# A change to a kernel

A Trainium2 kernel in raw Bass. Each change is traced through the code before it is run; then its result is given, and at the end why.

## The inputs

From the reference program:

~~~python
D_MODEL = 1024
BATCH = 1
SEQ = 512
DEPTH = 2
DEC_BATCH = 8
DEC_SEQ = 1
PAST_LEN = 2048
PAGE_SIZE = 128
N_A = DEPTH // 2
N_B = DEPTH - N_A
PLE_DIM = 256
EPS = 1e-6
GLA_HEADS = 4
GLA_DK = D_MODEL // 2
GLA_DV = D_MODEL
GLA_HK = GLA_DK // GLA_HEADS
GLA_HV = GLA_DV // GLA_HEADS
GATE_RANK = 16
GATE_NORM = 16.0
CHUNK = 64
GLA_IN = 2 * GLA_DK + 2 * GLA_DV + GATE_RANK
SB_HEADS = 16
SB_HD = D_MODEL // SB_HEADS
SB_WIDTH = SB_HEADS * SB_HD
Q_BLOCK = 128
SB_BIAS_INIT = -8.0
kernel_name = 'yoco_gla_stickbreaking_step'
_drawn_inputs = setup_inputs
def setup_inputs(seed: int = 0) -> dict:
    key = jax.random.key(seed)
    ks = jax.random.split(key, 24)
    n_pages = PAST_LEN // PAGE_SIZE
    n_pool = (DEC_BATCH * n_pages * 5) // 4
    def nrm(k, shape, scale=1.0):
        return jax.random.normal(k, shape, jnp.float32) * scale
    perm = jax.random.permutation(ks[5], n_pool)[:DEC_BATCH * n_pages]
    page_table = perm.reshape(DEC_BATCH, n_pages).astype(jnp.int32)
    return {
        'x_prompt': nrm(ks[0], (BATCH, SEQ, D_MODEL)),
        'x_sample': nrm(ks[1], (DEC_BATCH, DEC_SEQ, D_MODEL)),
        'state_gla': nrm(ks[2], (N_A, DEC_BATCH, GLA_HEADS, GLA_HK, GLA_HV), 0.3),
        'cache_k': nrm(ks[3], (n_pool, PAGE_SIZE, SB_HEADS, SB_HD)),
        'cache_v': nrm(ks[4], (n_pool, PAGE_SIZE, SB_HEADS, SB_HD)),
        'page_table': page_table,
        'p_prompt': nrm(ks[6], (DEPTH, BATCH, SEQ, PLE_DIM)),
        'p_sample': nrm(ks[7], (DEPTH, DEC_BATCH, DEC_SEQ, PLE_DIM)),
        'g_pre': 1.0 + nrm(ks[8], (DEPTH, D_MODEL), 0.05),
        'w_ple_gate': nrm(ks[9], (DEPTH, D_MODEL, D_MODEL), D_MODEL ** -0.5),
        'w_ple_up': nrm(ks[10], (DEPTH, PLE_DIM, D_MODEL), 0.5 * PLE_DIM ** -0.5),
        'g_ple': 1.0 + nrm(ks[11], (DEPTH, D_MODEL), 0.05),
        'gla_w_in': nrm(ks[12], (N_A, D_MODEL, GLA_IN), D_MODEL ** -0.5),
        'gla_w_gk2': nrm(ks[13], (N_A, GATE_RANK, GLA_DK), GATE_RANK ** -0.5),
        'gla_b_gk': nrm(ks[14], (N_A, GLA_DK), 0.1),
        'gla_g_out': 1.0 + nrm(ks[15], (N_A, GLA_HV), 0.05),
        'gla_w_out': nrm(ks[16], (N_A, GLA_DV, D_MODEL), 0.5 * GLA_DV ** -0.5),
        'g_kv': 1.0 + nrm(ks[17], (D_MODEL,), 0.05),
        'w_kv': nrm(ks[18], (D_MODEL, 2 * SB_WIDTH), D_MODEL ** -0.5),
        'sb_w_in': nrm(ks[19], (N_B, D_MODEL, 2 * SB_WIDTH), D_MODEL ** -0.5),
        'sb_bias': SB_BIAS_INIT + nrm(ks[22], (N_B, SB_HEADS), 0.3),
        'sb_w_out': nrm(ks[20], (N_B, SB_WIDTH, D_MODEL), 0.5 * SB_WIDTH ** -0.5),
        'g_final': 1.0 + nrm(ks[21], (D_MODEL,), 0.05),
    }
def setup_inputs(seed=0):
    import zlib
    import numpy as np
    out = dict(_drawn_inputs(seed))
    spreads = {}
    factors = {'cache_k': 8.0,
     'cache_v': 7.744,
     'g_ple': 8.0,
     'gla_g_out': 4.168,
     'sb_w_in': 8.0,
     'sb_bias': 8.0,
     'sb_w_out': 7.562}
    for name, (base, spread) in spreads.items():
        noise = np.random.default_rng([zlib.crc32(name.encode()), seed]).standard_normal(out[name].shape)
        drawn = base * np.exp(spread * noise) if base else spread * noise
        out[name] = __import__('jax').numpy.asarray(drawn.astype(out[name].dtype))
    for name, factor in factors.items():
        out[name] = (out[name] * factor).astype(out[name].dtype)
    return out
~~~

## The kernel

This version passes the check below. Parts that the changes do not touch are left out, as marked.

~~~python
import concourse.bass as bass
from concourse import mybir
from contextlib import ExitStack
F32 = mybir.dt.float32
F32R = mybir.dt.float32r
BF16 = mybir.dt.bfloat16
I32 = mybir.dt.int32
ALU = mybir.AluOpType
ACT = mybir.ActivationFunctionType
AX = mybir.AxisListType
P = 128
D = 1024
KT = D // P
NP_TOK = 512
NS = 8
T = NP_TOK + NS
H2 = T // 2
TB = NP_TOK // P
PLE = 256
EPS = 1e-6
GH, HK, HV = 4, 128, 256
# ... lines 22 to 32 left out
PHASES = {}
_j = _m = 0
for _name, _n, _per in (("gk", 2, 1), ("q", 4, 1), ("k", 4, 1), ("v", 8, 1), ("g", 8, 1), ("up0", 2, 4),
                        ("wo0", 8, 1), ("ple0", 8, 1), ("q1", 8, 1), ("g1", 8, 1), ("K", 8, 1), ("V", 8, 1),
                        ("up1", 2, 4), ("wo1", 8, 1), ("ple1", 8, 1)):
    PHASES[_name] = (_j, _n, _m)
# ... lines 39 to 41 left out
WITH_SAMPLES = ("g1", "K", "V", "up1", "wo1", "ple1")
# ... lines 43 to 45 left out
S_STAGES = (("qk", 8), ("v", 8), ("g", 8), ("wo", 8), ("up", 2), ("ple", 8), ("q1", 8))
S_BLOCKS = [(name, k) for name, n in S_STAGES for k in range(n)]
S_FIRST = {name: sum(n for _, n in S_STAGES[:i]) for i, (name, _) in enumerate(S_STAGES)}
S_DONE = {name: S_FIRST[name] + n for name, n in S_STAGES}
S_BANK = {"qk": 2, "v": 6, "g": 2, "wo": 5, "up": 6, "ple": 7, "q1": 5}
S_WIDE = S_FIRST["q1"]
NSB = len(S_BLOCKS)
PAGES_AT = {}
for _name, _c in (("v", (0, 0, 0, 1, 1, 1, 1, 1)), ("g", (1,) * 8), ("up0", (2, 2)), ("wo0", (2,) * 8), ("ple0", (2,) * 8),
                  ("q1", (3,) * 8), ("g1", (2,) * 8), ("K", (3,) * 8), ("V", (2,) * 8)):
# ... lines 56 to 59 left out
for _j in range(PHASES["up1"][0]):
    _n = min(NPAGES, _n + PAGES_AT.get(_j, 0))
    PAGES_THROUGH[_j] = _n
PAGES_THROUGH[PHASES["up1"][0] - 1] = NPAGES
# ... lines 64 to 67 left out
for _e, _s in enumerate(SLOT_OF):
# ... lines 69 to 100 left out
def query_job(b):
    if b < 2:
        return PHASES["v"][0] + 2
    return min(PHASES["up1"][0] - 1, 2 + next(j for j, n in PAGES_THROUGH.items() if n >= (b - 1) * NPG))
# ... lines 105 to 111 left out
        self.engine, self.sem, self.n = engine, sem, 0
# ... lines 113 to 120 left out
def build(nc, x_prompt, x_sample, state_gla, cache_k, cache_v, page_table, p_prompt, p_sample,
# ... lines 122 to 124 left out
    with ExitStack() as ctx:
# ... lines 126 to 138 left out
        hT = new("hT", [P, KT, T])
# ... lines 140 to 145 left out
        work = new("work", [P, 4, T])
        sqacc = new("sqacc", [P, T])
        rstd = new("rstd", [P, T])
        ident = new("ident", [P, P])
        ones = new("ones", [P, P])
# ... lines 151 to 171 left out
        xa_hi, xa_lo = new("xa_hi", [P, KT, T], F32R), new("xa_lo", [P, KT, T], F32R)
# ... lines 173 to 188 left out
        kmask = work[:, 2:4, :].rearrange("p a b -> p (a b)")[:, 0:NS * P].rearrange("p (b n) -> p b n", b=NS)
# ... lines 190 to 208 left out
        gE, gD = ([at(f"{n}{i}", [P, NP_TOK], F32, off_states + (2 * i + e) * size([P, NP_TOK])) for i in range(2)]
                  for e, n in enumerate(("gE", "gD")))
        end_gla = top[0]
        xin = at("xin", [P, TB, D], F32, off_phase)
# ... lines 213 to 215 left out
        up0T = [at(f"up0T{i}", [P, 4, NP_TOK], F32, o) for i, o in enumerate((off_phase + 2 * size([P, KT, T]), off_small))]
        oP = offA + size([P, KT, T])
        pin0 = at("pin0", [P, TB, PLE], F32, oP)
        pT_hi, pT_lo = (at(n, [P, 2, NP_TOK], F32R, oP + size([P, TB, PLE]) + i * size([P, 2, NP_TOK]))
                        for i, n in enumerate(("pT_hi", "pT_lo")))
        xb_hi, xb_lo = (at(n, [P, KT, T], F32R, offB + i * size([P, KT, T])) for i, n in enumerate(("xb_hi", "xb_lo")))
        top[0] = offA
        q1T = new("q1T", [P, KT, NP_TOK])
        K1T = new("K1T", [P, KT, T])
        assert top[0] <= off_phase
        top[0] = offB + 2 * size([P, KT, T])
        g1T = new("g1T", [P, KT, T])
# ... lines 228 to 233 left out
        up1T = at("up1T", [P, KT, T], F32, off_V1)
        pT1_hi, pT1_lo = (at(n, [P, 2, T], F32R, oP + i * size([P, 2, T])) for i, n in enumerate(("pT1_hi", "pT1_lo")))
# ... lines 236 to 247 left out
        pp = [ctx.enter_context(nc.psum_tensor(f"pp{i}", [P, 2, 512], F32)) for i in range(4)]
        bank = [pp[i // 2][:, i % 2, :] for i in range(8)]
# ... lines 250 to 254 left out
        def S(name):
            if name not in sems:
                sems[name] = ctx.enter_context(nc.semaphore(name))
            return sems[name]
        block = ctx.enter_context(nc.Block())
        def weight_pair_source(p):
            name = phase_of(2 * p)
            o = (2 * p - PHASES[name][0]) * P
            w, c0 = {"q": (gla_w_in[0], 0), "k": (gla_w_in[0], 512), "v": (gla_w_in[0], 1024),
                     "g": (gla_w_in[0], 2048), "wo0": (gla_w_out[0], 0), "ple0": (w_ple_gate[0], 0),
                     "q1": (sb_w_in[0], 0), "g1": (sb_w_in[0], D), "K": (w_kv, 0), "V": (w_kv, D),
# ... lines 266 to 276 left out
        def tokens_of(x_set):
            return T if x_set >= 3 else NP_TOK
# ... lines 279 to 295 left out
        def query_banks(b):
            return pp[3] if wide(query_job(b)) else pp[1]
        NARROW_QUERIES = sum(not wide(query_job(b)) for b in range(NS))
        @block.sync
        def _(sp):
# ... lines 301 to 317 left out
            def load_block(i):
                name, k = S_BLOCKS[i]
                w, c0 = {"qk": (gla_w_in[0], 0), "v": (gla_w_in[0], 1024), "g": (gla_w_in[0], 2048), "wo": (gla_w_out[0], 0),
                         "up": (w_ple_up[0], 0), "ple": (w_ple_gate[0], 0), "q1": (sb_w_in[0], 0)}[name]
# ... lines 322 to 365 left out
            sp.wait_ge(S("kv_ss"), 16 * 4)
# ... lines 367 to 370 left out
        def _(pool):
            own = Steps(pool, S("pool_steps"))
            own.then(nc.gpsimd.memset(ident[:], 0.0))
            nc.gpsimd.affine_select(out=ident[:], in_=ident[:], compare_op=ALU.not_equal, fill=1.0, base=0,
                                    pattern=[[-1, P]], channel_multiplier=1).then_inc(S("ident"), 1)
# ... lines 376 to 378 left out
            nc.gpsimd.memset(ones[:], 1.0)
            nc.gpsimd.memset(epsc[:], EPS)
            nc.gpsimd.memset(w_raw[:, 0, :], 0.0)
            own.wait()
            folds = fold[:].rearrange("p (g t) -> p g t", t=SW)
            for g in range(GH):
                own.did(nc.gpsimd.affine_select(out=m8[:], in_=m8[:], compare_op=ALU.not_equal, fill=1.0, base=-SW * g,
                                                pattern=[[-1, NS]], channel_multiplier=1))
                own.then(nc.gpsimd.affine_select(out=folds, in_=folds, compare_op=ALU.not_equal, fill=1.0, base=-SW * g,
                                                 pattern=[[0, GH], [-1, SW]], channel_multiplier=1))
            nc.gpsimd.affine_select(out=mb[:], in_=mb[:], compare_op=ALU.not_equal, fill=1.0, base=0,
                                    pattern=[[1, NS], [-1, SW]], channel_multiplier=0).then_inc(S("consts"), 1)
            pool.wait_ge(S("wgk_in"), 16)
            nc.gpsimd.tensor_copy(raw_pair(0)[:, :, 0:RANK], wgk[:]).then_inc(S("gk_raw"), 1)
            own.did(nc.gpsimd.memset(chmask[:], 1.0))
            own.did(nc.gpsimd.memset(attmask[:], 1.0))
            own.did(nc.gpsimd.memset(maskneg[:], NEG))
            own.wait()
            nc.gpsimd.tensor_copy(identb[:], ident[:])
            nc.gpsimd.affine_select(out=maskneg[:], in_=maskneg[:], compare_op=ALU.is_ge, fill=0.0, base=0,
                                    pattern=[[1, P]], channel_multiplier=-1)
            nc.gpsimd.memset(chmask[:, 0:NP_TOK:CH], 0.0)
# ... lines 401 to 420 stand in the diff
                        s = SLOT_OF[NSB + n]
                        pool.wait_ge(S("qb_in"), n // NPG + 1)
# ... lines 423 to 439 stand in the diff
            part = bmask.rearrange("p (h d) -> p h d", d=HD)
            own.then(nc.gpsimd.affine_select(out=part, in_=part, compare_op=ALU.not_equal, fill=1.0, base=0,
                                             pattern=[[1, SH], [0, HD]], channel_multiplier=-1))
            own.then(nc.gpsimd.affine_select(out=part, in_=part, compare_op=ALU.not_equal, fill=1.0, base=32,
                                             pattern=[[1, SH], [0, HD]], channel_multiplier=-1))
            own.then(nc.gpsimd.affine_select(out=part, in_=part, compare_op=ALU.not_equal, fill=1.0, base=64,
                                             pattern=[[1, SH], [0, HD]], channel_multiplier=-1))
            nc.gpsimd.affine_select(out=part, in_=part, compare_op=ALU.not_equal, fill=1.0, base=96,
# ... lines 448 to 455 stand in the diff
            def load_pair(p):
                if p >= NJOBS // 2:
                    return
                if p >= 2:
                    act.wait_ge(S("w_split"), 2 * (p - 1))
                src = (w_ple_up[int(phase_of(2 * p)[2])].rearrange("(k p) n -> p k n", p=P)
                       if phase_of(2 * p)[:2] == "up" else weight_pair_source(p))
                act.dma_start(raw_pair(p), src).then_inc(S(f"w_in{p % 2}"), 16)
            def split_hi(j):
                if j >= NJOBS:
                    return
                p = j // 2
                if p == 0:
                    act.wait_ge(S("gk_raw"), 1)
                else:
                    act.wait_ge(S(f"w_in{p % 2}"), 16 * ((p + 1) // 2))
                if j >= 2:
                    act.wait_ge(S("mm"), tiles_through(j - 2))
                if j == 3:
                    act.wait_ge(S("w_split"), 2)
                raw, hi, _ = split_views(j)
                nc.scalar.copy(hi, raw).then_inc(S("w_hi"), 1)
                if j % 2 == 0 and j:
                    load_pair(p + 1)
            def x_hi(n, src):
                g = x_gain(n)
                if g is None:
                    nc.scalar.copy(x_parts(n)[0], src).then_inc(S("x_hi"), 1)
                else:
# ... lines 485 to 494 stand in the diff
                    nc.scalar.activation(halves(rstd[:]), pp[3][:, :, 0:H2], ACT.Sqrt,
                                         bias=epsc[:], scale=1.0 / D).then_inc(S("r_sqrt"), 1)
            def sigmoid_tile(n, src, dst):
                nc.scalar.activation(dst, src, ACT.Sigmoid).then_inc(S("sigm"), 1)
            def s_square(i, src):
                nc.scalar.activation(sgS[:], src, ACT.Square, accum_out=ssq[:, i:i + 1]).then_inc(S("s_sq"), 1)
            def s_root(i, src, n):
                nc.scalar.activation(srt[:, i:i + 1], src, ACT.Sqrt, bias=epsc[:], scale=1.0 / n).then_inc(S("s_sqrt"), 1)
            act.dma_start(xin[:, :, :], x_prompt[0].rearrange("(b p) d -> p b d", p=P)).then_inc(S("x_in"), 16)
            act.dma_start(wgk[:, :, :], gla_w_in[0].rearrange("(k p) n -> p k n", p=P)[:, :, 3072:3072 + RANK]).then_inc(S("wgk_in"), 16)
            load_pair(1)
            act.wait_ge(S("consts"), 1)
            act.wait_ge(S("gcol_t"), 1)
            nc.scalar.copy(gcol[:], bank[7][:, 0:NVEC]).then_inc(S("gcol"), 1)
            act.wait_ge(S("xs_in"), 16 * 5)
            s_square(0, xs[:])
            act.wait_ge(S("bias_mm"), 1)
            s_root(0, sC[:, 320:321], D)
            nc.scalar.copy(biasbc[:], sC[:, 416:416 + SH])
            nc.scalar.activation(nbiasbc[:], sC[:, 416:416 + SH], ACT.Copy, scale=-1.0)
            nc.scalar.copy(biascol[:], sC[:, 432:433])
            nc.scalar.activation(nbiascol[:], sC[:, 432:433], ACT.Copy, scale=-1.0).then_inc(S("bias_out"), 1)
            for k in range(KT):
                act.wait_ge(S("x_T"), k + 1)
                x_hi(k, hT[:, k, 0:NP_TOK])
                square(k, hT[:, k, 0:NP_TOK])
# ... lines 521 to 600 left out
            def o_copies(h):
# ... lines 602 to 607 left out
                nc.scalar.activation(work[:, 0, 0:NP_TOK], bank[6], ACT.Square)
                nc.scalar.activation(work[:, 1, 0:NP_TOK], bank[7], ACT.Square).then_inc(S("o_out"), 1)
# ... lines 610 to 613 left out
            for u in range(8):
# ... lines 615 to 621 left out
                sigmoid_tile(u, gT[:, u, :], work[:, 2 + u % 2, 0:NP_TOK])
# ... lines 623 to 647 left out
            for u in range(8):
                j = PHASES["wo0"][0] + u
                split_hi(j + 1)
                act.wait_ge(S("evac"), tiles_through(j))
                x_hi(2 * KT + u, hT[:, u, 0:NP_TOK])
                square(KT + u, hT[:, u, 0:NP_TOK])
                queries_at(j)
            for u in range(8):
                j = PHASES["ple0"][0] + u
# ... lines 657 to 660 left out
                sigmoid_tile(8 + u, work[:, 2 + u % 2, 0:NP_TOK], work[:, 2 + u % 2, 0:NP_TOK])
                act.wait_ge(S("h_new"), u + 1)
                x_hi(3 * KT + u, hT[:, u, :])
                square(2 * KT + u, hT[:, u, :])
                queries_at(j)
            for u in range(8):
                j = PHASES["q1"][0] + u
# ... lines 668 to 671 left out
            def kv_tile(t):
# ... lines 673 to 678 left out
                if t % 4 == 0 and t:
                    act.wait_ge(S("kv_ss"), 16 * (t // 4))
                nc.scalar.copy(sqacc[0:NS, (t % 4) * P:(t % 4 + 1) * P], bank[5][0:NS, 0:P]).then_inc(S("kv_out"), 1)
# ... lines 682 to 685 left out
                if t % 4 == 3:
                    out = (k_sample if t < 8 else v_sample)[:, 0].rearrange("b h d -> b (h d)")
                    c0 = (u - 3) * P
                    act.dma_start(out[:, c0:c0 + 512], sqacc[0:NS, 0:512]).then_inc(S("kv_ss"), 16)
                if t == 15:
                    act.dma_start(v_prompt[0].rearrange("(b p) h d -> p b (h d)", p=P), V1[:, :, :]).then_inc(S("v_st"), 16)
            for i in range(24):
# ... lines 693 to 695 left out
                if i < 8:
# ... lines 697 to 699 left out
                    sigmoid_tile(16 + i, g1T[:, i, :], work[:, 2 + i % 2, :])
                if i == 7:
                    act.wait_ge(S("mm"), last_tile("g1"))
                    for k in range(KT):
                        x_hi(4 * KT + k, hT[:, k, :])
# ... lines 705 to 758 left out
            for c in range(2):
                act.wait_ge(S("pt"), 3 + c)
                nc.scalar.copy(pT1_hi[:, c, 0:NP_TOK], bank[4 + c])
                nc.scalar.copy(pT1_hi[:, c, NP_TOK:T], bank[(3, 6)[c]][:, 0:NS]).then_inc(S("pt_hi"), 1)
            act.wait_ge(S("v_used"), NPAGES // QUAD)
            split_hi(PHASES["up1"][0])
            split_hi(PHASES["up1"][0] + 1)
# ... lines 766 to 769 left out
            for u in range(8):
# ... lines 771 to 773 left out
                x_hi(6 * KT + u, hT[:, u, :])
                square(3 * KT + u, hT[:, u, :])
            for u in range(8):
# ... lines 777 to 781 left out
                sigmoid_tile(24 + u, work[:, 2 + u % 2, :], work[:, 2 + u % 2, :])
                act.wait_ge(S("h_new"), 8 + u + 1)
                square(4 * KT + u, hT[:, u, :])
# ... lines 785 to 790 left out
        def _(dve):
# ... lines 792 to 807 left out
            def product_of(j):
                m = tiles_through(j) - 1
                dve.wait_ge(S("mm"), m + 1)
                if wide(j):
                    return pp[m % 2][:, :, 0:H2], halves
# ... lines 813 to 816 left out
            def recip(i):
                dve.wait_ge(S("r_sqrt"), i + 1)
                t = NP_TOK if i < 2 else T
                own.then(nc.vector.reciprocal(rstd[:, 0:t], rstd[:, 0:t]))
            def s_recip(i):
                dve.wait_ge(S("s_sqrt"), i + 1)
                nc.vector.reciprocal(srstd[:, i:i + 1], srt[:, i:i + 1]).then_inc(S("s_rstd"), 1)
                dve.wait_ge(S("s_rstd"), i + 1)
            def s_stationary(dst, g0):
                gain = (gcol[:, g0:g0 + 2].unsqueeze(2).unsqueeze(3).to_broadcast([P, SV, GH, SW]) if g0 == GOUT else
                        gcol[:, g0:g0 + KT].rearrange("p (g v) -> p v g", v=SV).unsqueeze(3).to_broadcast([P, SV, GH, SW]))
                nc.vector.tensor_tensor(dst[:].rearrange("p v (g t) -> p v g t", g=GH), by_feature(sB[:, 0:HV]), gain,
                                        ALU.mult).then_inc(S("s_hs"), 1)
            nc.vector.memset(xs[:], 0.0).then_inc(S("s_zero"), 1)
            nc.vector.memset(psS[:], 0.0).then_inc(S("s_zero"), 1)
            dve.wait_ge(S("bias_in"), 16)
            nc.vector.tensor_copy(biasrow[0:1, SH:P].rearrange("o (b h) -> o b h", h=SH),
                                  biasrow[0:1, 0:SH].unsqueeze(1).to_broadcast([1, NS - 1, SH])).then_inc(S("bias_row"), 1)
            dve.wait_ge(S("gcol"), 1)
            dve.wait_ge(S("s_t"), 1)
            s_stationary(hsA, 0)
            nc.vector.tensor_copy(pTs[:], sB[:, HV:HV + 2 * SW].rearrange("p (c t) -> p c t", c=2)).then_inc(S("s_p"), 1)
# ... lines 839 to 845 stand in the diff
            split_lo(0)
            split_lo(1)
            dve.wait_ge(S("s_lr"), 1)
            nc.vector.tensor_scalar(lrS[:], sB[0:SW, 336:336 + RANK], srstd[0:SW, 0:1], None, ALU.mult).then_inc(S("s_qk"), 1)
            dve.wait_ge(S("s_used"), S_DONE["qk"])
            rows = sA["qk"]
            nc.vector.tensor_scalar(qkS[:, 0:HK], rows[:, 0:HK], srstd[:, 0:1], HK ** -0.5, ALU.mult,
                                    ALU.mult).then_inc(S("s_qk"), 1)
            nc.vector.tensor_scalar(qkS[:, HK:2 * HK], rows[:, HK:2 * HK], srstd[:, 0:1], None, ALU.mult).then_inc(S("s_qk"), 1)
            dve.wait_ge(S("s_qk"), 3)
            nc.vector.tensor_tensor(kmask, qkS[:, HK:2 * HK].unsqueeze(1).to_broadcast([P, NS, HK]),
                                    m8[:].unsqueeze(2).to_broadcast([P, NS, HK]), ALU.mult).then_inc(S("s_kmask"), 1)
            recip(0)
            src, _ = product_of(0)
            nc.vector.tensor_tensor(sqacc[0:RANK, 0:NP_TOK], src[0:RANK], rstd[0:RANK, 0:NP_TOK], ALU.mult).then_inc(S("evac"), 1)
            split_lo(2)
            dve.wait_ge(S("s_t"), 2)
            nc.vector.tensor_copy(lrT[:], sB[0:RANK, 352:352 + SW]).then_inc(S("s_lrt"), 1)
            nc.vector.tensor_tensor(qmask[:], sB[:, 0:P].rearrange("p (h t) -> p h t", h=GH).unsqueeze(2).to_broadcast([P, GH, NS, SW]),
                                    mb[:].unsqueeze(1).to_broadcast([P, GH, NS, SW]), ALU.mult).then_inc(S("s_qmask"), 1)
            dve.wait_ge(S("s_gk"), 1)
            nc.vector.tensor_tensor(dzS[:], sC[:, 384:384 + GH * NS].rearrange("p (h b) -> p h b", h=GH),
                                    gcol[:, BGK:BGK + GH].unsqueeze(2).to_broadcast([P, GH, NS]), ALU.add).then_inc(S("s_dz"), 1)
# ... lines 869 to 876 left out
            def sample_states(b):
                dve.wait_ge(S("s_outer"), (b // 2 + 1) * 2 * GH)
                for h in range(GH):
                    n = b * GH + h
                    nc.vector.scalar_tensor_tensor(s0[:, n, :], s0[:, n, :], deS[:, h, b:b + 1],
                                                   bank[4 + h][:, b % 2 * HV:(b % 2 + 1) * HV], ALU.mult, ALU.add).then_inc(S("s_new"), 1)
            q_out(0)
            for h in range(GH):
                dve.wait_ge(S("gk_mm"), h + 1)
                nc.vector.tensor_scalar(gkT[:, h, :], bank[4 + h], gcol[:, BGK + h:BGK + h + 1], None, ALU.add).then_inc(S("gk_out"), 1)
# ... lines 887 to 905 left out
            nc.vector.tensor_tensor(xs[:], xs[:], sA["wo"], ALU.add).then_inc(S("s_h"), 1)
# ... lines 907 to 915 left out
            nc.vector.tensor_tensor(xs[:], xs[:], sgS[:], ALU.add).then_inc(S("s_h"), 1)
            split_lo(11)
            normed(PHASES["v"][0], work[:, 2, :])
            dve.wait_ge(S("s_t"), 5)
            s_stationary(hsB, 8)
            nc.vector.tensor_copy(hT[:, :, NP_TOK:T].rearrange("p (g v) t -> p v g t", v=SV),
                                  by_feature(sB[:, 0:HV])[:, :, :, 0:NS]).then_inc(S("s_h"), 1)
            s_recip(3)
            def score_pages(job):
                for n in pages_at(job):
# ... lines 926 to 932 left out
                    nc.vector.tensor_reduce(zall[:, n % NPG, b * SH:(b + 1) * SH], at.rearrange("p (h d) -> p h d", d=HD),
                                            AX.X, ALU.add).then_inc(S("k_used"), 1)
            def decays_sum(h):
# ... lines 936 to 940 left out
                own.then(nc.vector.tensor_tensor_scan(g, chmask[:], g, 0.0, ALU.mult, ALU.add))
# ... lines 942 to 950 left out
            for u in range(1, 8):
# ... lines 952 to 955 left out
                normed(j, work[:, 2 + u % 2, :])
                if u == 1:
                    dve.wait_ge(S("s_used"), S_DONE["q1"])
                    nc.vector.tensor_scalar(q1L[:], sA["q1"], srstd[:, 3:4], None, ALU.mult).then_inc(S("s_q1"), 1)
# ... lines 960 to 964 left out
            def state_steps(h):
# ... lines 966 to 968 left out
                for c in range(NCH):
# ... lines 970 to 974 left out
                    else:
                        dve.wait_ge(S("st_step"), h * NCH + c)
                        ins = nc.vector.scalar_tensor_tensor(states[:, c, :], states[:, c - 1, :],
                                                             dec[:, h, c:c + 1], kv, ALU.mult, ALU.add)
                    ins.then_inc(S("st_step"), 1)
            def gate_o(h):
# ... lines 981 to 985 left out
                for vt, o in enumerate((qT, kT)):
# ... lines 987 to 991 left out
            for u in range(8):
# ... lines 993 to 997 left out
                nc.vector.tensor_tensor(gT[:, u, :], gT[:, u, :], work[:, 2 + u % 2, 0:NP_TOK], ALU.mult).then_inc(S("silu"), 1)
# ... lines 999 to 1011 left out
            def up_tiles(j, dst):
                for c in range(4):
                    m = tiles_through(j) - 4 + c
                    dve.wait_ge(S("mm"), m + 1)
                    if wide(j):
                        ins = nc.vector.tensor_copy(halves(dst[c]), pp[m % 2][:, :, 0:H2])
# ... lines 1018 to 1033 left out
            def add_residual(j, u):
                src, like = product_of(j)
                nc.vector.tensor_tensor(like(hT[:, u, :]), src, like(hT[:, u, :]), ALU.add).then_inc(S("evac"), 1)
            def add_gated(j, u, up, n):
                t = T if wide(j) else NP_TOK
                g = work[:, 2 + u % 2, 0:t]
                normed(j, work[:, 2 + u % 2, :])
                dve.wait_ge(S("sigm"), n + 1)
                own.then(nc.vector.tensor_tensor(g, g, up, ALU.mult))
                nc.vector.tensor_tensor(hT[:, u, 0:t], hT[:, u, 0:t], g, ALU.add).then_inc(S("h_new"), 1)
            for u in range(8):
                j = PHASES["wo0"][0] + u
                split_lo(j + 1)
                add_residual(j, u)
                x_lo(2 * KT + u, hT[:, u, 0:NP_TOK])
                score_pages(j)
            for u in range(8):
                j = PHASES["ple0"][0] + u
# ... lines 1052 to 1055 left out
                x_lo(3 * KT + u, hT[:, u, :])
                score_pages(j)
            for u in range(8):
                j = PHASES["q1"][0] + u
# ... lines 1060 to 1064 left out
            for i in range(24):
# ... lines 1066 to 1069 left out
                if i < 8:
                    normed(j, g1T[:, u, :])
                    dve.wait_ge(S("sigm"), 16 + u + 1)
                    nc.vector.tensor_tensor(g1T[:, u, :], g1T[:, u, :], work[:, 2 + u % 2, :], ALU.mult).then_inc(S("silu"), 1)
                    if i == 7:
                        for k in range(KT):
                            x_lo(4 * KT + k, hT[:, k, :])
                elif i < 16:
                    normed(j, K1T[:, u, :])
                else:
                    if u >= 2:
                        dve.wait_ge(S("kv_t"), 8 + u - 1)
                    normed(j, work[:, 2 + u % 2, :])
# ... lines 1083 to 1087 left out
            def head_products(h):
                dve.wait_ge(S("sig_p"), h + 1)
                A, C = psig[h % 2], pcum[h % 2]
                for q in range(TB):
                    n, s = (q + 1) * P, SEG[q]
                    rev = C[:, s + n - 1:s - 1:-1] if s else C[:, n - 1::-1]
                    own.did(nc.vector.tensor_tensor_scan(rev, rev, ones[:, 0:1].to_broadcast([P, n]), 1.0,
# ... lines 1095 to 1104 left out
            def sample_rows(b):
# ... lines 1106 to 1108 left out
                nc.vector.tensor_tensor(ob.rearrange("p (t n) -> p t n", t=2), pp[3][:, :, :],
# ... lines 1110 to 1121 left out
            own.then(nc.vector.tensor_tensor_scan(scum[:, PAST - 1::-1], scum[:, PAST - 1::-1],
                                                  ones[:, 0:1].to_broadcast([P, PAST]), 1.0, ALU.mult, ALU.mult))
# ... lines 1124 to 1142 left out
            for c in range(2):
                dve.wait_ge(S("pt_hi"), 3 + c)
                embed_lo(pT1_hi[:, c, 0:NP_TOK], pT1_lo[:, c, 0:NP_TOK], bank[4 + c], False)
                embed_lo(pT1_hi[:, c, NP_TOK:T], pT1_lo[:, c, NP_TOK:T], bank[(3, 6)[c]][:, 0:NS], True)
            j = PHASES["up1"][0]
# ... lines 1148 to 1155 left out
            for u in range(8):
# ... lines 1157 to 1159 left out
                x_lo(6 * KT + u, hT[:, u, :])
# ... lines 1161 to 1167 left out
            for k in range(KT):
                if k >= 2:
                    dve.wait_ge(S("yt_t"), k - 1)
                nc.vector.scalar_tensor_tensor(work[:, 2 + k % 2, :], hT[:, k, :], gcol[:, GFINAL + k:GFINAL + k + 1],
                                               rstd[:], ALU.mult, ALU.mult).then_inc(S("y_t"), 1)
        @block.tensor
        def _(pe):
            pe.wait_ge(S("consts"), 1)
            pe.wait_ge(S("vec_in"), 96)
            nc.tensor.transpose(bank[7][:, 0:NVEC], vrows[:, :], ident[0:NVEC, 0:NVEC]).then_inc(S("gcol_t"), 1)
            def s_transposed(src):
                for v in range(SV):
                    last = nc.tensor.transpose(sB[:, v * P:(v + 1) * P], src[:, v * P:(v + 1) * P], ident[:])
# ... lines 1181 to 1185 left out
            def s_rows(name, hs):
                n = dict(S_STAGES)[name]
# ... lines 1188 to 1201 left out
            def product(j, x0, wait_x=False):
# ... lines 1203 to 1207 left out
                for k in range(KT):
# ... lines 1209 to 1211 left out
                    for w, x, first in ((wh, xh, True), (wh, xl, False), (wl, xh, False)):
                        if wide(j):
                            for t in range(2):
                                last = nc.tensor.matmul(pp[m % 2][:, t, 0:H2], w[:, k, :], x[:, t * H2:(t + 1) * H2],
                                                        start=(k == 0 and first), stop=(k == KT - 1 and w is wl))
                        else:
                            last = nc.tensor.matmul(bank[m % 2], w[:, k, :], x[:, 0:NP_TOK],
                                                    start=(k == 0 and first), stop=(k == KT - 1 and w is wl))
                last.then_inc(S("mm"), 1)
            def up_product(j, p_hi, p_lo, n):
                pe.wait_ge(S("w_split"), j + 1)
                pe.wait_ge(S("p_ready"), n)
                _, wh, wl = split_views(j)
                for c in range(4):
                    m = tiles_through(j) - 4 + c
                    pe.wait_ge(S("evac"), m - 1)
                    for k in range(2):
                        for w, x, first in ((wh, p_hi, True), (wh, p_lo, False), (wl, p_hi, False)):
                            if wide(j):
                                for t in range(2):
                                    last = nc.tensor.matmul(pp[m % 2][:, t, 0:H2], w[:, k, c * P:(c + 1) * P],
                                                            x[:, k, t * H2:(t + 1) * H2],
                                                            start=(k == 0 and first), stop=(k == 1 and w is wl))
                            else:
# ... lines 1236 to 1250 stand in the diff
                if samples:
                    last = nc.tensor.transpose(bank[5][0:NS, 0:P], src[:, NP_TOK:T], ident[:])
                last.then_inc(done, 1)
            def query_everywhere(b):
                if b:
                    pe.wait_ge(S("qb_in"), b)
                else:
                    pe.wait_ge(S("s_q1"), 1)
                    pe.wait_ge(S("s_sqrt"), 4)
                if query_banks(b) is pp[3]:
                    pe.wait_ge(S("r_sqrt"), 3)
                for g in range(GH):
                    last = nc.tensor.matmul(query_banks(b)[:, g // 2, (g % 2) * HV:(g % 2 + 1) * HV],
                                            ident[:, SW * g + b:SW * g + b + 1].to_broadcast([P, P]), q1L[:],
                                            start=True, stop=True)
                last.then_inc(S("qb_mm"), 1)
            def queries_at(j):
                for b in range(NS):
                    if query_job(b) == j:
                        query_everywhere(b)
            pe.wait_ge(S("xs_in"), 16 * 5)
            for c in range(2):
                nc.tensor.transpose(sB[:, HV + c * SW:HV + (c + 1) * SW], psS[:, c * P:(c + 1) * P], ident[0:SW, 0:SW])
            s_transposed(xs)
            s_sum(1)
            pe.wait_ge(S("bias_row"), 1)
            nc.tensor.matmul(sC[:, 416:416 + SH], ones[0:1, :], biasrow[0:1, 0:SH], start=True, stop=True)
            nc.tensor.matmul(sC[:, 432:433], biasrow[0:1, :], ones[0:1, 0:1], start=True, stop=True).then_inc(S("bias_mm"), 1)
# ... lines 1279 to 1289 stand in the diff
            for k in range(KT):
                last = nc.tensor.matmul(sB[0:SW, 336:336 + RANK], hsA[:, k % SV, SW * (k // SV):SW * (k // SV + 1)], wgk[:, k, :],
                                        start=(k == 0), stop=(k == KT - 1))
            last.then_inc(S("s_lr"), 1)
# ... lines 1294 to 1300 stand in the diff
            pe.wait_ge(S("s_lrt"), 1)
            pe.wait_ge(S("w2_in"), 16)
            for h in range(GH):
                last = nc.tensor.matmul(sC[:, 384 + h * NS:384 + (h + 1) * NS], w2[:, h * P:(h + 1) * P], lrT[:, 0:NS],
                                        start=True, stop=True)
            last.then_inc(S("s_gk"), 1)
            pe.wait_ge(S("x_T"), KT)
            s_rows("v", hsA)
            product(PHASES["q"][0], 0)
            pe.wait_ge(S("evac"), 1)
            pe.wait_ge(S("s_v"), 1)
            for h in range(GH):
                nc.tensor.matmul(bank[4 + h], w2[:, h * P:(h + 1) * P], sqacc[0:RANK, 0:NP_TOK],
                                 start=True, stop=True).then_inc(S("gk_mm"), 1)
            def s_outer(b):
                if b == 0:
                    pe.wait_ge(S("s_kmask"), 1)
                    pe.wait_ge(S("s_v"), 1)
                    pe.wait_ge(S("gk_out"), GH)
                if b >= 2:
                    pe.wait_ge(S("s_new"), b // 2 * 2 * GH)
# ... lines 1322 to 1362 left out
            def v_tile(u):
# ... lines 1364 to 1366 left out
                token_major(work[:, 2 + u % 2, :], S("v_t"), samples=False)
            for u in range(1, 8):
                product(PHASES["v"][0] + u, 0)
                v_tile(u - 1)
                if u == 1:
                    pe.wait_ge(S("s_hs"), 4)
                    s_rows("q1", hsB)
                queries_at(PHASES["v"][0] + u)
            def gla_scores(h):
# ... lines 1376 to 1380 left out
                for b in range(TB):
                    last = nc.tensor.transpose(bank[4][:, b * P:(b + 1) * P], kT[:, h, b * P:(b + 1) * P], ident[:])
# ... lines 1383 to 1413 left out
            def gla_square_sum(h):
                pe.wait_ge(S("o_out"), h + 1)
                pe.wait_ge(S("kd_out"), min(h + 2, GH))
                for vt in range(2):
                    last = nc.tensor.matmul(bank[4], ones[:], work[:, vt, 0:NP_TOK], start=(vt == 0), stop=(vt == 1))
# ... lines 1419 to 1424 left out
                if u % 2 == 0:
                    if h:
                        gla_output(h - 1)
                    gla_scores(h)
                else:
                    if h:
                        gla_square_sum(h - 1)
                    gla_states(h)
                queries_at(PHASES["g"][0] + u)
            def embedded(pin, c, bk):
                for b in range(TB):
                    last = nc.tensor.transpose(bank[bk][:, b * P:(b + 1) * P], pin[:, b, c * P:(c + 1) * P], ident[:])
                return last
            gla_output(GH - 1)
            pe.wait_ge(S("p_in"), 16)
            embedded(pin0, 0, 5).then_inc(S("pt"), 1)
            gla_square_sum(GH - 1)
            pe.wait_ge(S("p_ready"), 1)
            embedded(pin0, 1, 5).then_inc(S("pt"), 1)
            for u in range(2):
                up_product(PHASES["up0"][0] + u, pT_hi, pT_lo, 2)
# ... lines 1446 to 1461 stand in the diff
                if t:
                    pe.wait_ge(S("kv_out"), t)
                token_major(K1T[:, t, :] if t < 8 else work[:, 2 + t % 2, :], S("kv_t"))
            pe.wait_ge(S("qb_in"), NARROW_QUERIES)
            for i in range(24):
                product(PHASES["g1"][0] + i, (4 if i >= 8 else 3) * KT, wait_x=(i == 8))
                queries_at(PHASES["g1"][0] + i)
                if i >= KV_LAG + 8:
                    kv_transposes(i - KV_LAG - 8)
            for t in range(16 - KV_LAG, 16):
                kv_transposes(t)
            def sample_scores_back(g):
                if g == 0:
                    pe.wait_ge(S("k_used"), NPAGES)
                    pe.wait_ge(S("qb_in"), NS)
                if g >= 2:
                    pe.wait_ge(S("s1_sig"), g - 1)
                for c in range(4):
                    last = nc.tensor.transpose(bank[6 + g % 2][:, c * P:(c + 1) * P], zall[:, g * 4 + c, :], ident[:])
                last.then_inc(S("z_t"), 1)
            def sample_weights_back(g):
# ... lines 1483 to 1486 left out
                for c in range(4):
                    j = g * 4 + c
                    last = nc.tensor.transpose(bank[6 + g % 2][:, c * P:(c + 1) * P], ssig[:, j * P:(j + 1) * P], ident[:])
# ... lines 1490 to 1505 left out
            def weights_back(h):
# ... lines 1507 to 1510 left out
                for kb in range(TB):
                    bk, c0 = AB[kb]
                    for q in range(kb, TB):
                        last = nc.tensor.transpose(bank[bk][:, c0 + (q - kb) * P:c0 + (q - kb + 1) * P],
                                                   psig[h % 2][:, PSEG[q] + kb * P:PSEG[q] + (kb + 1) * P], ident[:])
# ... lines 1516 to 1527 left out
            def value_quad(m0):
# ... lines 1529 to 1533 left out
                for t in range(2):
                    for g in range(QUAD):
                        c = (j0 + g) * P + b * SH
                        last = nc.tensor.matmul(pp[3][32 * g:32 * g + 32, t, :], zs[:, c:c + 32],
# ... lines 1538 to 1540 left out
            def sample_features(b):
                pe.wait_ge(S("ob"), b + 1)
                for i in range(KT):
                    last = nc.tensor.matmul(bank[6][:, i:i + 1], ob[:, i * P:(i + 1) * P], ones[:, 0:1], start=True, stop=True)
# ... lines 1545 to 1567 left out
            for h in range(EARLY + 2, SH):
                if h + 1 < SH:
                    scores(h + 1)
                todo = halves_at(h)
                for s in todo:
                    if s and s % 2 == 0:
                        sample_features(s // 2 - 1)
                    for m in range(s * NPG // 2, (s + 1) * NPG // 2, QUAD):
                        value_quad(m)
                    if s == todo[0]:
                        weights_back(h)
                values(h)
            sample_features(NS - 1)
            pe.wait_ge(S("so1_used"), NS)
            pe.wait_ge(S("p1_in"), 32)
            pe.wait_ge(S("u1_out"), KT)
            for c in range(2):
                embedded(pin1, c, 4 + c)
                nc.tensor.transpose(bank[(3, 6)[c]][:, 0:NS], ps1[:, c * P:(c + 1) * P],
                                    ident[0:NS, 0:NS]).then_inc(S("pt"), 1)
            for u in range(2):
# ... lines 1589 to 1599 stand in the diff
                    pe.wait_ge(S("y_out"), k - 1)
                src = work[:, 2 + k % 2, :]
                for b in range(TB):
                    nc.tensor.transpose(bank[4 + k % 2][:, b * P:(b + 1) * P], src[:, b * P:(b + 1) * P], ident[:])
                nc.tensor.transpose(bank[6 + k % 2][0:NS, 0:P], src[:, NP_TOK:T], ident[:]).then_inc(S("yt_t"), 1)
KV_LAG = 1
_INS = ['x_prompt', 'x_sample', 'state_gla', 'cache_k', 'cache_v', 'page_table', 'p_prompt', 'p_sample',
        'g_pre', 'w_ple_gate', 'w_ple_up', 'g_ple', 'gla_w_in', 'gla_w_gk2', 'gla_b_gk', 'gla_g_out', 'gla_w_out',
        'g_kv', 'w_kv', 'sb_w_in', 'sb_bias', 'sb_w_out', 'g_final']
_OUTS = [(1, 512, 1024), (8, 1, 1024), (1, 1, 4, 128, 256), (1, 8, 4, 128, 256),
         (1, 512, 16, 64), (1, 512, 16, 64), (8, 1, 16, 64), (8, 1, 16, 64)]
def kernel(**inputs):
    import numpy as _np
    import concourse.bacc as _bacc
    from concourse import mybir as _mybir
    from concourse.bass_utils import run_bass_kernel_spmd as _run
    nc = _bacc.Bacc("TRN2", target_bir_lowering=False, num_devices=1)
    arrays, args = {}, []
    for name in _INS:
        a = _np.ascontiguousarray(inputs[name])
        arrays[f"in_{name}_dram"] = a
        args.append(nc.dram_tensor(f"in_{name}_dram", a.shape, _mybir.dt.from_np(a.dtype), kind="ExternalInput").ap())
    for i, shape in enumerate(_OUTS):
# ... lines 1623 to 1626 left out
~~~

## The check

Each version is built for the chip and then run in the instruction-level simulator with its race detector on. The run must end, and the outputs must be finite and agree with the reference within bounds. A version can fail by a data race, a semaphore race, a deadlock, NaN or inf, wrong values, a read of memory that it has not written, or a refusal by the build. The simulator fills memory that was never written with NaN and refuses most reads of bytes that still belong to an earlier tile.

## Change 1, to the kernel above

~~~diff
--- before.py
+++ after.py
@@ -401,20 +401,6 @@
             own.then(nc.gpsimd.memset(attmask[0:CH, CH:P], 0.0))
             nc.gpsimd.affine_select(out=attmask[:], in_=attmask[:], compare_op=ALU.is_ge, fill=0.0, base=0,
                                     pattern=[[1, P]], channel_multiplier=-1).then_inc(S("masks"), 1)
-            def sum_squares(n):
-                t = NP_TOK if n < 2 * KT else T
-                pool.wait_ge(S("sq"), n + 1)
-                if n % KT == 0:
-                    if n:
-                        pool.wait_ge(S("ss_mm"), n // KT)
-                    if n == KT:
-                        pool.wait_ge(S("gk_mm"), GH)
-                    if n == 3 * KT:
-                        pool.wait_ge(S("kv_ss"), 64)
-                    nc.gpsimd.tensor_copy(sqacc[:, 0:t], work[:, n % 2, 0:t]).then_inc(S("sq_added"), 1)
-                else:
-                    pool.wait_ge(S("sq_added"), n)
-                    nc.gpsimd.tensor_tensor(sqacc[:, 0:t], sqacc[:, 0:t], work[:, n % 2, 0:t], ALU.add).then_inc(S("sq_added"), 1)
             def multiply_pages(job):
                 for n in pages_at(job):
                     if on_pool(n):
@@ -423,17 +409,11 @@
                         pool.wait_ge(S(f"slot_in{s}"), 16 * SLOT_TURN[NSB + n])
                         nc.gpsimd.tensor_tensor(slot[s][:], slot[s][:], qb[:, (n // NPG) % 2, :],
                                                 ALU.mult).then_inc(S("k_mul_pool"), 1)
-            for n in range(KT):
-                sum_squares(n)
             pool.wait_ge(S("s_used"), S_WIDE)
             nc.gpsimd.memset(attT[:], 0.0).then_inc(S("att_zero"), 1)
             for j in range(PHASES["v"][0], PHASES["wo0"][0]):
                 multiply_pages(j)
-            for i, name in enumerate(("wo0", "ple0")):
-                for u in range(8):
-                    sum_squares((1 + i) * KT + u)
-                    multiply_pages(PHASES[name][0] + u)
-            for j in range(PHASES["q1"][0], PHASES["up1"][0]):
+            for j in range(PHASES["wo0"][0], PHASES["up1"][0]):
                 multiply_pages(j)
             pool.wait_ge(S("k_used"), NPAGES)
             own.then(nc.gpsimd.memset(bmask, 0.0))
@@ -448,8 +428,6 @@
                                     pattern=[[1, SH], [0, HD]], channel_multiplier=-1).then_inc(S("bmask"), 1)
             pool.wait_ge(S("z_t"), 4)
             nc.gpsimd.memset(zs[:, NPG * P:ZW], 0.0).then_inc(S("zs_pad"), 1)
-            for n in range(3 * KT, 5 * KT):
-                sum_squares(n)
         @block.scalar
         def _(act):
             own = Steps(act, S("act_steps"))
@@ -485,10 +463,10 @@
                     nc.scalar.activation(x_parts(n)[0], src, ACT.Copy, scale=g).then_inc(S("x_hi"), 1)
             def square(n, src):
                 if n >= 2:
-                    act.wait_ge(S("sq_added"), n - 1)
+                    act.wait_ge(S("sq_summed"), n - 1)
                 nc.scalar.activation(work[:, n % 2, 0:tokens_of((0, 2, 3, 5, 6)[n // KT])], src, ACT.Square).then_inc(S("sq"), 1)
             def rms(i):
-                act.wait_ge(S("ss_mm"), i + 1)
+                act.wait_ge(S("sq_summed"), KT * (i + 1))
                 if i < 2:
                     nc.scalar.activation(rstd[:, 0:NP_TOK], bank[7], ACT.Sqrt, bias=epsc[:], scale=1.0 / D).then_inc(S("r_sqrt"), 1)
                 else:
@@ -839,7 +817,7 @@
             s_recip(0)
             for k in range(KT):
                 dve.wait_ge(S("xt"), k + 1)
-                nc.vector.tensor_copy(hT[:, k, 0:NP_TOK], bank[4 + k % 4]).then_inc(S("x_T"), 1)
+                nc.vector.tensor_copy(hT[:, k, 0:NP_TOK], bank[4 + k % 3]).then_inc(S("x_T"), 1)
                 if k:
                     x_lo(k - 1, hT[:, k - 1, 0:NP_TOK])
             x_lo(KT - 1, hT[:, KT - 1, 0:NP_TOK])
@@ -1236,15 +1214,18 @@
                                 last = nc.tensor.matmul(bank[m % 2], w[:, k, c * P:(c + 1) * P], x[:, k, :],
                                                         start=(k == 0 and first), stop=(k == 1 and w is wl))
                     last.then_inc(S("mm"), 1)
-            def square_sum(i):
-                pe.wait_ge(S("sq_added"), KT * (i + 1))
+            def add_squares(i, k):
+                n = i * KT + k
+                pe.wait_ge(S("sq"), n + 1)
+                if i and k == 0:
+                    pe.wait_ge(S("r_sqrt"), i)
+                sq, flags = work[:, n % 2, :], dict(start=(k == 0), stop=(k == KT - 1))
                 if i < 2:
-                    nc.tensor.matmul(bank[7], ones[:], sqacc[:, 0:NP_TOK], start=True, stop=True).then_inc(S("ss_mm"), 1)
+                    nc.tensor.matmul(bank[7], ones[:], sq[:, 0:NP_TOK], **flags).then_inc(S("sq_summed"), 1)
                     return
                 for t in range(2):
-                    last = nc.tensor.matmul(pp[3][:, t, 0:H2], ones[:], sqacc[:, t * H2:(t + 1) * H2],
-                                            start=True, stop=True)
-                last.then_inc(S("ss_mm"), 1)
+                    last = nc.tensor.matmul(pp[3][:, t, 0:H2], ones[:], sq[:, t * H2:(t + 1) * H2], **flags)
+                last.then_inc(S("sq_summed"), 1)
             def token_major(src, done, samples=True):
                 for b in range(TB):
                     last = nc.tensor.transpose(bank[4][:, b * P:(b + 1) * P], src[:, b * P:(b + 1) * P], ident[:])
@@ -1279,11 +1260,15 @@
             pe.wait_ge(S("x_in"), 16)
             pe.wait_ge(S("gcol"), 1)
             for k in range(KT):
-                if k >= 4:
-                    pe.wait_ge(S("x_T"), k - 3)
+                if k >= 3:
+                    pe.wait_ge(S("x_T"), k - 2)
                 for b in range(TB):
-                    last = nc.tensor.transpose(bank[4 + k % 4][:, b * P:(b + 1) * P], xin[:, b, k * P:(k + 1) * P], ident[:])
+                    last = nc.tensor.transpose(bank[4 + k % 3][:, b * P:(b + 1) * P], xin[:, b, k * P:(k + 1) * P], ident[:])
                 last.then_inc(S("xt"), 1)
+                if k >= 2:
+                    add_squares(0, k - 2)
+            add_squares(0, KT - 2)
+            add_squares(0, KT - 1)
             pe.wait_ge(S("s_hs"), 1)
             pe.wait_ge(S("s_p"), 1)
             pe.wait_ge(S("wgk_in"), 16)
@@ -1294,7 +1279,6 @@
             pe.wait_ge(S("bias_out"), 1)
             s_rows("qk", hsA)
             product(0, 0, wait_x=True)
-            square_sum(0)
             pe.wait_ge(S("s_qk"), 3)
             nc.tensor.transpose(sB[:, 0:P], qkS[:, 0:P], ident[:])
             nc.tensor.transpose(sB[0:RANK, 352:352 + SW], lrS[:], ident[0:SW, 0:SW]).then_inc(S("s_t"), 1)
@@ -1446,16 +1430,20 @@
                 queries_at(PHASES["up0"][0] + u)
             for u in range(8):
                 product(PHASES["wo0"][0] + u, KT, wait_x=(u == 0))
+                if u:
+                    add_squares(1, u - 1)
                 queries_at(PHASES["wo0"][0] + u)
             for u in range(8):
                 product(PHASES["ple0"][0] + u, 2 * KT, wait_x=(u == 0))
                 if u == 0:
-                    square_sum(1)
+                    add_squares(1, KT - 1)
+                else:
+                    add_squares(2, u - 1)
                 queries_at(PHASES["ple0"][0] + u)
             for u in range(8):
                 product(PHASES["q1"][0] + u, 3 * KT, wait_x=(u == 0))
                 if u == 0:
-                    square_sum(2)
+                    add_squares(2, KT - 1)
                 queries_at(PHASES["q1"][0] + u)
             def kv_transposes(t):
                 pe.wait_ge(S("evac"), PHASES["K"][2] + t + 1)
@@ -1589,11 +1577,15 @@
                 up_product(PHASES["up1"][0] + u, pT1_hi, pT1_lo, 4)
             for u in range(8):
                 product(PHASES["wo1"][0] + u, 5 * KT, wait_x=(u == 0))
+                if u:
+                    add_squares(3, u - 1)
             for u in range(8):
                 product(PHASES["ple1"][0] + u, 6 * KT, wait_x=(u == 0))
                 if u == 0:
-                    square_sum(3)
-            square_sum(4)
+                    add_squares(3, KT - 1)
+                else:
+                    add_squares(4, u - 1)
+            add_squares(4, KT - 1)
             for k in range(KT):
                 pe.wait_ge(S("y_t"), k + 1)
                 if k >= 2:
~~~

### Trace

**Step 1. Hunks in order.**
- Pool loses `sum_squares`: it read `work[:,0/1]`, wrote `sqacc`, waited on `sq`, `ss_mm`, `gk_mm`, `kv_ss`, and incremented `sq_added`.
- The Pool tail keeps `multiply_pages`, merged into one loop from wo0 to up1, and drops the last 16 sums.
- ACT `square` waits on `sq_summed >= n-1`; `rms(i)` waits on `sq_summed >= 8(i+1)`.
- DVE copies of x come from `bank[4 + k % 3]`, so banks 4, 5, 6.
- PE `square_sum` becomes `add_squares(i,k)`: a matmul per square, accumulating in bank 7 (i<2) or `pp[3]` (banks 6 and 7).
- The PE x transposes rotate over three banks with `x_T >= k-2`, and the squares follow by two.
- `square_sum(0)` is removed; calls are spread over wo0, ple0, q1, wo1, ple1 and the end.

**Step 2. Setup loop, first trips.** PE k=0 and k=1 transpose into banks 4 and 5 with no wait. At k=2 bank 6 is filled, then `add_squares(0,0)` waits `sq >= 1`. ACT's `square(0)` needs `x_T >= 1`, and DVE gives that from `xt >= 1`. Then `square(2)` waits `sq_summed >= 1`, which is exactly this matmul. At k=3 bank 4 is reused after `x_T >= 1`, so DVE has read k=0. No cycle.

**Step 3. Middle and last trips.** k=5 reuses bank 6 (from k=2) after `x_T >= 3`. k=7 reuses bank 5 (from k=4) after `x_T >= 5`. `square(7)` waits `sq_summed >= 6`, given by `add_squares(0,5)`, issued at k=7. The two trailing calls take `sq` 7 and 8. The count reaches 8, and `rms(0)` wants 8. ACT reads only `hT`, so DVE is the only reader of the transposed banks.

**Step 4. Is bank 7 free for group 0?** Earlier it held the gcol transpose, read by `nc.scalar.copy(gcol[:], bank[7][:, 0:NVEC])`. PE has `pe.wait_ge(S("gcol"), 1)` before the loop, which orders it. The transposes no longer visit bank 7, so no other `start` clears its bits in mid-group; the Trainium skill's PSUM page says such a clear covers the whole bank per quadrant. Between the group's end and `rms(0)`, PE writes `sA["qk"]` (bank 2), `sB`, `sC`, the narrow products (banks 0 and 1) and bank 6 for v. The definitions of `sB` and `sC` are left out. `sC` cannot have shared banks 4 to 7 safely with the old rotation, since `biasbc` was read from it while transposes ran. The next printed writer of bank 7 is `gk_mm`, after `evac >= 1`; DVE gives that after `recip(0)`, hence after `r_sqrt >= 1`.

**Step 5. Group 1, wo0.** Could bank 7 still have GLA readers? `o_copies` reads banks 6 and 7 on ACT, and gate_o's deciding lines are left out. `product(wo0, KT, wait_x=True)` needs the gated output parts first, and `add_squares(1,0)` stands after the second product. It also waits `r_sqrt >= 1`. For u=1 PE waits `sq >= 9`; ACT's `square(8)` follows `evac` for wo0's tile 0, waits `sq_summed >= 7` and finds 8. For u=7, `add_squares(1,6)` wants `sq >= 15`. `square(15)` waits 14, given by `add_squares(1,5)` at u=6. `add_squares(1,7)` comes after ple0's product 0, whose `wait_x` needs `x_hi` of tile 7, which ACT issues after `square(14)`, needing 13. This closes too.

**Step 6. Group 1 against queries.** Queries in wo0, ple0 and q1 are narrow, since those names are not in `WITH_SAMPLES`, so they write `pp[1]`, banks 2 and 3. Narrow products use banks 0 and 1. Neither touches the open group. Wide queries write `pp[3]` but begin at g1, and wait `r_sqrt >= 3`. Group 2 closes after q1's product 0 and is read by `rms(2)`, so the wait covers it.

**Step 7. Group 2, ple0.** `add_squares(2,0)` at u=1 waits `sq >= 17` and `r_sqrt >= 2`, so bank 7's old sum has been read. `square(16)` needs `h_new >= 1`, hence `recip(1)` and the sigmoid of tile 0, which need only product 0 and `sq_summed >= 16` from u=0. No circle. At u=7, `add_squares(2,6)` wants 23; `square(23)` waits 22 from u=6. The two matmuls per square lie in separate banks, each with its own start at k=0, 260 columns wide. `last.then_inc` covers both, because matmuls complete in program order. Tokens agree: sets 0 and 2 are narrow; 3, 5 and 6 are T wide.

**Step 8. Groups 3 and 4.** Group 3 now begins at wo1 u=1, earlier than before. The last users of `pp[3]` before it are `value_quad` (read by `sample_rows`), `sample_features` and the small transpose in bank 6. PE waits `so1_used >= NS`, and up1 waits `p_ready` 4, which follows the read of `bank[6][:, 0:NS]` by `embed_lo`. `pT1_hi`'s copy precedes through `pt_hi`. Group 4 waits `r_sqrt >= 4`; `rms(3)` needs 32, reached in ple1 u=0. The end call brings 40 for `rms(4)`. The y transposes into bank 6 or 7 come after `y_t`, hence after `rstd`.

**Step 9. Slot reuse of `work[:,0/1]`.** `square(n)` overwrites the slot of n-2; the wait for n-1 means squares 0 to n-2 are summed. `o_copies` writes both slots later on ACT, after `rms(0)` saw 8. `square(8)` over `o_copies` data follows `evac` of wo0, which is behind `gla_square_sum` on PE.

**Step 10. What Pool's removed waits protected.** `sqacc` is no longer written by Pool, so its DVE use for gk and its ACT use for kv have no Pool rival. The `attT` memset waits `s_used >= S_WIDE`; PE's sample rows come after all group 0 sums, so the old order is still implied. `multiply_pages` has its own `qb_in` and `slot_in` waits, so losing the square pacing only lets it run earlier. The bmask memset waits `k_used >= NPAGES`, and DVE's last scoring lies after `recip(2)`. `zs` keeps `z_t >= 4`.

**Step 11. Orphan waits.** No printed line waits on `ss_mm` or `sq_added` any more; a wait in the left-out lines would hang, but none is shown. `sq_summed` has one producer, PE. The operands `ones`, `sq` are F32 in SBUF with F32 PSUM output, the same form as `gla_square_sum`.

**Step 12. Weighing.** No fault was found. The riskiest new access is the long-open group in banks 6 and 7 during ple0 and wo1. It is closed by `query_banks` choosing `pp[1]` for narrow jobs, by `pe.wait_ge(S("r_sqrt"), i)` and by the `so1_used` and `p_ready` waits. The remaining risk lies in hidden lines. The forecast is a pass.

Verdict before the run: it passes the check (chance of passing: 87 in 100).

### Result

The version passed the check. It also gave the right result on a Trainium2 chip.

## Why change 1 passed

A near version failed with a data race:

~~~text
PsumBankConflict: PSUM bank conflict (core 0): DVE READ(pp3) and the earlier PE WRITE(pp3) both use PSUM bank 7, partitions 0-31, and nothing orders them: the earlier instruction is PE instruction #85 and engine DVE is only synchronized with PE instructions through #83.
Prior Instruction I-7316 :  PE Matmult wait:S[sq]>=5 out=[dt.float32@pp3_set+512:[[1024, 128], [1, 512]]] in=[dt.float32@work_55_set:[[2080, 128], [1, 512]], dt.float32@ones_59_set:[[128, 128], [1, 128]]] start_tensor_calc=False stop_tensor_calc=False tile_size=(128, 128) tile_position=(0, 0)  update:S[sq_summed]++1
[cut]
~~~

From that version to this one:

~~~diff
--- before.py
+++ after.py
@@ -818,5 +818,5 @@
             for k in range(KT):
                 dve.wait_ge(S("xt"), k + 1)
-                nc.vector.tensor_copy(hT[:, k, 0:NP_TOK], bank[4 + k % 4]).then_inc(S("x_T"), 1)
+                nc.vector.tensor_copy(hT[:, k, 0:NP_TOK], bank[4 + k % 3]).then_inc(S("x_T"), 1)
                 if k:
                     x_lo(k - 1, hT[:, k - 1, 0:NP_TOK])
@@ -1261,9 +1261,13 @@
             pe.wait_ge(S("gcol"), 1)
             for k in range(KT):
-                if k >= 4:
-                    pe.wait_ge(S("x_T"), k - 3)
+                if k >= 3:
+                    pe.wait_ge(S("x_T"), k - 2)
                 for b in range(TB):
-                    last = nc.tensor.transpose(bank[4 + k % 4][:, b * P:(b + 1) * P], xin[:, b, k * P:(k + 1) * P], ident[:])
+                    last = nc.tensor.transpose(bank[4 + k % 3][:, b * P:(b + 1) * P], xin[:, b, k * P:(k + 1) * P], ident[:])
                 last.then_inc(S("xt"), 1)
+                if k >= 2:
+                    add_squares(0, k - 2)
+            add_squares(0, KT - 2)
+            add_squares(0, KT - 1)
             pe.wait_ge(S("s_hs"), 1)
             pe.wait_ge(S("s_p"), 1)
@@ -1275,6 +1279,4 @@
             pe.wait_ge(S("bias_out"), 1)
             s_rows("qk", hsA)
-            for k in range(KT):
-                add_squares(0, k)
             product(0, 0, wait_x=True)
             pe.wait_ge(S("s_qk"), 3)
~~~

The riskiest place is the x loop at the start, where DVE drains transposes from PSUM while PE opens the sum of squares in `bank[7]`. PE waits for `sq`, and ACT's square of tile k shows only that DVE has copied tile k, not later tiles. Here both sides use `bank[4 + k % 3]`, so the copies touch banks 4, 5 and 6 only. `pe.wait_ge(S("x_T"), k - 2)` guards each reuse, and the earlier read of bank 7 is closed by `pe.wait_ge(S("gcol"), 1)`.

The near version kept `bank[4 + k % 4]`, which puts k=3 and k=7 in bank 7, and ran all group 0 squares after the loop. Its message names a PE matmul with `wait:S[sq]>=5`, which is `add_squares(0, 4)`, against a DVE read of bank 7. Five squares imply `x_T` of at least 5, so the k=3 copy is over; the unordered read is likely the k=7 copy.

In the kernel before the change, `square_sum(0)` waited `sq_added` of 8, hence all eight squares and copies.

The rule is on the skill's PSUM page and in the message: two engines must not use one bank and quadrant at once, so a semaphore must order them. A chip run of the passing version gave the right result; the near version on a chip is not run.

The trace in hindsight. Steps 3 and 4 decided it: the copies rotate over banks 4 to 6, and `gcol` orders the last earlier read of bank 7. Step 4 argued from cleared bits, while the near version's message shows a plain bank conflict with DVE's read.

Recounted: `square(7)` needs 6, `square(15)` needs 14, `rms(3)` needs 32.

Step 4 guessed where `sC` lies; steps 5, 6, 9 and 10 leaned on left-out lines such as `gate_o`, `wide` and the calls of `rms` and `recip`. Step 12 ranked the later groups as riskiest, but the near run failed in group 0. The pass settles, for the simulator, that no hidden wait on `ss_mm` or `sq_added` hangs it; the chip run gave right values.

To carry over. When a reduction moves to PE and opens a PSUM bank earlier, list every other engine's reads of that bank, and check that the semaphore PE waits on implies the last of them, not just the one for the same tile.
